# A change to a kernel

A Trainium2 kernel in raw Bass. Each change is traced through the code before it is run; then its result is given, and at the end why.

## The inputs

From the reference program:

~~~python
D_MODEL = 1024
BATCH = 1
SEQ = 256
DEPTH = 2
GRID_W = 64
CTX_LEN = 256
EPS = 1e-6
ROPE_BASE = 10000.0
ATTN_BLOCK = 128
A_HEADS = 4
A_DK = 128
A_DV = 128
A_WIDTH = A_HEADS * A_DK
HGRN_CHUNK = 16
B_HEADS = 4
B_HALF = 64
B_DV = 2 * B_HALF
B_WIDTH = B_HEADS * B_DV
EVEN_IN = 5 * A_WIDTH + 3 * B_WIDTH
C_HEADS = 16
C_KV_HEADS = 4
C_HEAD_DIM = 64
C_WINDOW = 128
ODD_IN = (C_HEADS + 2 * C_KV_HEADS) * C_HEAD_DIM
N_EXPERTS = 16
N_GROUPS = 4
EXPERTS_PER_GROUP = N_EXPERTS // N_GROUPS
TOP_K = 2
D_EXPERT = 1024
MOE_BLOCK = 128
N_EVEN = (DEPTH + 1) // 2
N_ODD = DEPTH // 2
F32 = jnp.float32
DEPTH_2 = 1
F_GROUP_W = 128
F_WIDTH = D_MODEL // 2
F_GROUPS = F_WIDTH // F_GROUP_W
D_INNER = (3 * D_MODEL) // 2
SSD_HEAD_DIM = 64
SSD_HEADS = D_INNER // SSD_HEAD_DIM
SSD_GROUPS = 4
D_STATE = 128
CONV_W = 3
CHUNK = 128
CONV_CH = D_INNER + 2 * SSD_GROUPS * D_STATE
N_BRANCH = 2
P_IN = F_WIDTH + D_INNER + CONV_CH + 2 * SSD_HEADS + N_BRANCH * D_MODEL
EC_FACTOR = 2
def setup_inputs(seed=0):
    out = dict(first_inputs(seed))
    for name, value in second_inputs(seed + 1).items():
        if name != "x":
            out[name + "_2"] = value
    return out
def setup_inputs(seed=0):
    import zlib
    import numpy as np
    out = dict(_drawn_inputs(seed))
    spreads = {}
    factors = {'hgrn_lb_logits': 3.872,
     'hgrn_onorm_g': 3.215,
     'swa_sink': 8.0,
     'norm_ffn_post_2': 4.029,
     'd_skip_2': 2.953}
    for name, (base, spread) in spreads.items():
        noise = np.random.default_rng([zlib.crc32(name.encode()), seed]).standard_normal(out[name].shape)
        drawn = base * np.exp(spread * noise) if base else spread * noise
        out[name] = __import__('jax').numpy.asarray(drawn.astype(out[name].dtype))
    for name, factor in factors.items():
        out[name] = (out[name] * factor).astype(out[name].dtype)
    return out
~~~

## The kernel

This version passes the check below. Parts that the changes do not touch are left out, as marked.

~~~python
import math
import numpy as np
import concourse.bass as bass
from concourse import mybir
P = 128
D = 1024
NS = 5
SLOT = 8 * 512
F32 = mybir.dt.float32
U32 = mybir.dt.uint32
I32 = mybir.dt.int32
F32R = mybir.dt.float32r
# ... lines 13 to 76 left out
        self.sem, self.base, self.step = sem, base, step
    def __call__(self, n):
        return self.sem, self.base + self.step * (n + 1)
class Signals:
    def __init__(self, nc):
        self.nc, self.idle, self.made = nc, {}, 0
    def new(self, name, by, step=1):
        idle = self.idle.setdefault(by, [])
        if idle:
            sem, base = idle.pop(0)
        else:
            self.made += 1
            sem, base = self.nc.alloc_semaphore(f"{name}_{self.made}"), 0
        sig = Sig(sem, base, step)
        sig.by = by
        return sig
# ... lines 93 to 97 left out
        self.eng, self.sem, self.n = eng, sem, 0
# ... lines 99 to 104 left out
    def settle(self, ins):
        self.add(ins)
        self.eng.wait_ge(self.sem, self.n)
class Pieces:
    def __init__(self):
        self.rows, self.at = [], {}
        self.slot, self.use, self.prev, self.order, self.count = [], [], [], [], {"pe": 0, "dve": 0}
    def add(self, key, src, by, k=8, width=512):
        self.at[key] = len(self.rows)
# ... lines 114 to 116 left out
    def place(self, slots, start, end, extra=(), once=(), first=0, going=None):
# ... lines 118 to 135 left out
def program(nc, I, out):
    pe, dve, act, pool, sp = nc.tensor, nc.vector, nc.scalar, nc.gpsimd, nc.sync
    S = Signals(nc)
    vs = Steps(dve, nc.alloc_semaphore("vector_step"))
    gs = Steps(pool, nc.alloc_semaphore("gpsimd_step"))
    met = {e: Steps(e, nc.alloc_semaphore(f"{n}_met")) for e, n in ((pe, "tensor"), (dve, "vector"), (act, "scalar"))}
# ... lines 142 to 152 left out
    def tile(name, words, at, dt=F32, parts=P):
# ... lines 154 to 162 left out
    X = fixed("X", 4 * D).rearrange("p (c d) -> p c d", c=4)
# ... lines 164 to 178 left out
    def bank(i, n=1):
        return PS[:, i * 512:(i + n) * 512]
    def room(name, words, at, dt=F32, parts=P):
# ... lines 182 to 199 left out
    def mm(o, l, r, start, stop, **kw):
        return pe.matmul(o, l, r, start=start, stop=stop, **kw)
    W = Pieces()
# ... lines 203 to 256 left out
    moe2 = len(W.rows)
# ... lines 258 to 264 left out
    end2 = len(W.rows)
    W.place(range(NS), 0, end0)
    W.place(range(NS), end0, end1, extra=(5, 6, 7, 10), first=moe1 + NS)
    W.place(range(3), end1, moe2)
    W.place((), moe2, end2, extra=(3, 4, 8, 11, 9), once=(9,), first=moe2 + 3, going=moe2 - 3)
# ... lines 270 to 275 left out
    def piece(key):
        n = W.at[key]
        s, (_, _, k, width) = W.slot[n], W.rows[n]
        a = ring_t[:, s * SLOT:(s + 1) * SLOT] if s < NS else wide_slots[s]
        return chunked(a[:, 0:k * width], k), n
# ... lines 281 to 285 left out
    def landed(n):
        return landed_sems[W.slot[n]], 16 * (W.use[n] + 1)
    def consumed(n):
        return used(W.order[n])
# ... lines 290 to 307 left out
    def sync_pieces(start, end):
        for n in range(start, end):
            src, by, k, width = W.rows[n]
            before = W.prev[n]
            if before is not None and W.rows[before][1] == "pe":
                sp.wait_ge(*consumed(before))
            elif before is not None:
                sp.wait_ge(*cut_low(last_unit[before]))
            dst, _ = piece(next_key[n])
            sp.dma_start(dst, src).then_inc(landed(n)[0], 16)
    next_key = {n: key for key, n in W.at.items()}
    class Cut:
# ... lines 320 to 337 left out
        def vector(self, i):
            if i >= self.n:
                return
            w, _ = self.weights(i)
# ... lines 342 to 344 left out
        def tensor_T(self, i, outs, parts, q):
# ... lines 346 to 348 left out
            for j, o in enumerate(outs):
                sl = slice(j * P, (j + 1) * P)
# ... lines 351 to 356 left out
        def tensor(self, i, outs, parts, q, first, last):
            h, l = (two(a) for a in self.bufs[i % len(self.bufs)])
            pe.wait_ge(*self.low(self.first + i))
            for o, (th, tl) in zip(outs, parts):
                for c in range(2):
# ... lines 362 to 364 left out
                    end = mm(o, tl(2 * q + c), h[:, c, :], False, e_)
            end.then_inc(self.done.sem, 1)
        def tensor_row(self, i, outs, parts, k):
# ... lines 368 to 373 left out
            for j, o in enumerate(outs):
                end = mm(o, xl, h[:, j, :], False, k == 7)
            end.then_inc(self.done.sem, 1)
# ... lines 377 to 380 left out
    def normed(chunks, shift, scale, U, HT, rs, squares, there=(), mod_there=()):
# ... lines 382 to 390 left out
        def of_bank(t):
            r = groups[t // 4]
            for j in range(2):
                k = 2 * (t % 4) + j
                yield (HT[:, k, 256 * r:256 * r + 256], bank(t)[:, 256 * j:256 * j + 256],
                       MT[:, k, scale + r:scale + r + 1], MT[:, k, shift + r:shift + r + 1])
        class stage:
            def scalar():
                if squares is not None:
                    for s in there:
                        act.wait_ge(*s)
                    for i, c in enumerate(chunks):
                        if i:
                            act.wait_ge(*squared(i - 1))
                        act.activation(squares, X[:, c, :], ACT.Square, accum_out=rs[:, i:i + 1]).then_inc(squared.sem, 1)
                act.wait_ge(*meant(0))
                act.activation(rs[:, 0:n], rs[:, 0:n], ACT.Sqrt).then_inc(rooted.sem, 1)
                act.wait_ge(*inverted(0))
                for i in range(1, n, 2):
                    act.mul(U[:, chunks[i], :], X[:, chunks[i], :], rs[:, i:i + 1]).then_inc(odd_made.sem, 1)
                act.wait_ge(*mod_kept(0))
                for t in range(1, nb, 2):
                    act.wait_ge(*turned(t))
                    for dst, src, by, plus in of_bank(t):
                        ins = act.activation(dst, src, ACT.Identity, bias=plus, scale=by)
                    ins.then_inc(odd.sem, 1)
            def vector_mean():
                if squares is not None:
# ... lines 419 to 422 left out
                dve.tensor_scalar(rs[:, 0:n], rs[:, 0:n], 1.0 / D, EPS, ALU.mult, ALU.add).then_inc(meant.sem, 1)
# ... lines 424 to 426 left out
            def vector_rows():
                dve.wait_ge(*rooted(0))
                dve.reciprocal(rs[:, 0:n], rs[:, 0:n]).then_inc(inverted.sem, 1)
                dve.wait_ge(*inverted(0))
                for i in range(0, n, 2):
                    dve.tensor_scalar(U[:, chunks[i], :], X[:, chunks[i], :], rs[:, i:i + 1], None, ALU.mult).then_inc(even_made.sem, 1)
            def vector_out():
                dve.wait_ge(*mod_kept(0))
                for t in range(0, nb, 2):
                    dve.wait_ge(*turned(t))
                    for dst, src, by, plus in of_bank(t):
                        ins = dve.tensor_scalar(dst, src, by, plus, ALU.mult, ALU.add)
# ... lines 439 to 468 left out
        S.retire(n if squares is not None else 0, squared)
# ... lines 470 to 482 left out
    h4 = lambda a: a.rearrange("p (h t) -> p h t", h=4)
    allc = (0, 1, 2, 3)
    mod_place = [room("mod_place", 1536, at) for at in (9984, 14336, 12032, 12032, 12032, 12032, 19456, 19456)]
    MODS = []
    for tag, half, bias, gains, dst, js in (
# ... lines 488 to 492 left out
        for h in range(2):
            MODS.append((tag, half, bias, gains, dst, js, h))
# ... lines 495 to 507 left out
    def mod_gpsimd(u):
        _, _, bias, gains, _, _, h = MODS[u]
        _, GB, br = mod_tiles(u)
        sl = slice(512 * h, 512 * h + 512)
# ... lines 512 to 522 left out
    def mod_tensor(u):
        tag, half, _, _, _, js, h = MODS[u]
        sums, _, br = mod_tiles(u)
        groups, whole = mod_banks(u)
        for j in js:
            w, n = piece((tag, j, h))
            pe.wait_ge(*landed(n))
            if j == js[0] and u:
                pe.wait_ge(*(mod_taken if u < 6 else mod_done)(u - 1))
            for c in range(8):
                q = c % 4
                last = mm(groups[32 * q:32 * q + 32, :], CP[:, half, c, 10 - 2 * j:42 - 2 * j], w[:, c, :],
                          j == js[0] and c < 4, j == js[-1] and c > 3, skip_group_check=True)
            last.then_inc(used.sem, 1)
            yield
# ... lines 538 to 546 left out
        yield
    def mod_vector(u):
        tag, _, _, _, dst, js, h = MODS[u]
        sums, GB, _ = mod_tiles(u)
        for _ in js:
            yield
        dve.wait_ge(*consumed(W.at[tag, js[-1], h]))
        dve.tensor_copy(sums, mod_banks(u)[0]).then_inc(mod_taken.sem, 1)
        o = MOD[:, 512 * h:512 * h + 512] if dst is None else GB
# ... lines 556 to 558 left out
        yield
    def mod_scalar(u):
        _, _, _, _, dst, js, h = MODS[u]
        _, GB, _ = mod_tiles(u)
        for _ in js:
            yield
        act.wait_ge(*mod_done(u))
        act.dma_start(dst[:, 512 * h:512 * h + 512], GB).then_inc(mod_out.sem, 16)
        yield
    def all_of(g):
        for _ in g:
            pass
    def in_turns(*parts):
        parts = list(parts)
        while parts:
            for g in list(parts):
                for _ in g:
                    break
                else:
                    parts.remove(g)
    c_in, consts_in, x_in = (S.new(n, "sp_q", 16) for n in ("c_in", "consts_in", "x_in"))
# ... lines 580 to 582 left out
    def front_sync():
        for n, name in enumerate(("c", "c_ctx", "c_2", "c_ctx_2")):
            v = I[name] if name in ("c_ctx", "c_ctx_2") else I[name][0]
            sp.dma_start(c_rows[8 * n:8 * n + 8, :], v.rearrange("(a b) -> a b", b=P)).then_inc(c_in.sem, 16)
        sp.dma_start(KC, I["consts"][:, 0:C_KEEP]).then_inc(consts_in.sem, 16)
        sp.dma_start(X[:, 0:2, :], I["x"][0].rearrange("(c p) d -> p c d", p=P)).then_inc(x_in.sem, 16)
        sp.dma_start(X[:, 2:4, :], I["ctx"][0].rearrange("(c p) d -> p c d", p=P)).then_inc(x_in.sem, 16)
        sync_pieces(0, end0)
    def front_tensor():
# ... lines 592 to 596 left out
        for u in range(2):
            all_of(mod_tensor(u))
# ... lines 599 to 604 left out
    def front_vector():
# ... lines 606 to 610 left out
        for half in range(2):
            for r in range(2):
                dve.tensor_copy(CP[:, half, :, 10 + r], CT[:, 16 * half + 8 * r:16 * half + 8 * r + 8]).then_inc(c_set.sem, 1)
        normed0.vector_mean()
        normed0.vector_rows()
        for u in range(2):
            all_of(mod_vector(u))
# ... lines 618 to 636 left out
    Q, FF, FB = (fm(room(n, 2048, 2048 * i)) for i, n in enumerate(("Q", "FF", "FB")))
    V = chunked(room("V", 2048, 6144), 4)
    lv = room("levels", 352, 8192)
    small_top[0] = 8
    lbr, on, lg, lb, oml, t8 = small(128), small(128), small(24), small(8), small(8), small(8)
# ... lines 642 to 661 left out
    def part_scalar(HT, HP, q):
        sl = slice(2 * q, 2 * q + 2)
        act.copy(HP[0][:, sl, :], HT[:, sl, :]).then_inc(part_high.sem, 1)
    def part_vector(HT, HP, q):
        sl = slice(2 * q, 2 * q + 2)
        dve.wait_ge(*part_high(q))
        dve.tensor_tensor(HP[1][:, sl, :], HT[:, sl, :], HP[0][:, sl, :].bitcast(F32), ALU.subtract).then_inc(part_low.sem, 1)
    def project_a_scalar():
# ... lines 670 to 677 left out
        for n in range(3):
# ... lines 679 to 683 left out
            for h in range(4):
                dst = (Q, FF, FB)[n][:, :, h, :]
                ins = act.activation(dst, chunked(bank(4 * (n % 2) + h), 4), ACT.Silu if n == 0 else ACT.Sigmoid)
# ... lines 687 to 694 left out
    def project_a_vector():
# ... lines 696 to 744 left out
        for c in allc:
            dve.tensor_copy(V[:, c, :], bank(4 + c)).then_inc(v_taken.sem, 1)
# ... lines 747 to 780 left out
    for d in range(2):
        recur.append({n: S.new(f"{n}_{d}", by) for by, names in (
            ("dve", ("diff", "weighed", "gathered", "grown", "o_taken", "left", "keyed", "s_taken")),
            ("act", ("end_exp", "exped", "grow_exp", "left_exp", "t_taken", "placed", "assembled")),
            ("pe", ("scored", "o_made", "t_made", "s_made"))) for n in names})
    def chunk_order(d):
        return ((2, 3, 0, 1), (3, 2, 1, 0))[d]
    def hgrn_bank(d, k):
        return bank(3 * d + k % 3)
    def halves(d):
        return (1, 0) if d == 0 else (0, 1)
    def level_bank(d, step, l):
        return hgrn_bank(d, 10 * step + max(l - 1, 0))
    def level_view(a, l):
        return a.rearrange("p (n s b) -> p n s b", s=2, b=64 >> l)
    def level_tiles(d, step, l):
        e2, _, ee, kk, qq, _, _, _ = hgrn_tiles[d]
# ... lines 798 to 800 left out
    def hgrn_vector(d):
        _, lt, _, _, _, A_, tA, Sf = hgrn_tiles[d]
        near_ = near_blocks[d]
        S_, et, R = h4(Sf), ets[d], recur[d]
        end = 127 if d == 0 else 0
        qs, ks = halves(d)
        def take_output(step):
            c = chunk_order(d)[step]
            b = hgrn_bank(d, 10 * step + 8)
# ... lines 810 to 816 left out
        def take_state(step):
            b = hgrn_bank(d, 10 * step + 9)
            dve.wait_ge(*R["s_made"](step))
            if step == 0:
                ins = dve.tensor_copy(Sf, b)
            else:
                dve.wait_ge(*R["end_exp"](step))
                for h in range(4):
                    ins = dve.scalar_tensor_tensor(out=S_[:, h, :], in0=S_[:, h, :], scalar=et[:, h:h + 1],
                                                   in1=h4(b)[:, h, :], op0=ALU.mult, op1=ALU.add)
            ins.then_inc(R["s_taken"].sem, 1)
        for step, c in enumerate(chunk_order(d)):
            Qf = Q[:, c, :, :].rearrange("p h t -> p (h t)")
            kt_, cum = keys_and_sums(d, c)
            yield
            for i in range(10):
# ... lines 833 to 836 left out
                if i < 7:
# ... lines 838 to 845 left out
                    e, _ = level_tiles(d, step, l)
# ... lines 847 to 862 left out
                if 4 <= i:
# ... lines 864 to 868 left out
                    if l == 2:
# ... lines 870 to 872 left out
                        ins = dve.tensor_tensor(h4(near_), h4(b), mask4, ALU.mult)
                    else:
                        dve.wait_ge(*R["gathered"](6 * step + l - 3))
                        ins = dve.copy_predicated(h4(near_), mask4.bitcast(U32), h4(b))
                    ins.then_inc(R["gathered"].sem, 1)
                if i == 7 and step < 3:
                    dve.tensor_tensor(h4(lt), h4(cum)[:, :, end:end + 1].to_broadcast([P, 4, P]), h4(cum),
                                      ALU.subtract).then_inc(R["left"].sem, 1)
                yield
# ... lines 882 to 886 left out
            yield
            yield
            yield
        take_output(3)
    def hgrn_scalar(d):
        _, lt, _, _, _, A_, tA, Sf = hgrn_tiles[d]
        et, R = ets[d], recur[d]
        end = 127 if d == 0 else 0
        qs, ks = halves(d)
        def place_far(step):
            b = h4(level_bank(d, step, 0))
# ... lines 898 to 902 left out
            for at, n in ((0, 64), (0, 32), (64, 32)):
                s_, t_ = slice(at + n * ks, at + n * ks + n), slice(at + n * qs, at + n * qs + n)
                ins = act.copy(h4(A_)[s_, :, t_], b[s_, :, t_])
            ins.then_inc(R["placed"].sem, 1)
        for step, c in enumerate(chunk_order(d)):
            _, cum = keys_and_sums(d, c)
            yield
            for i in range(10):
# ... lines 911 to 918 left out
                if i == 6 and step < 3:
                    if step:
                        act.wait_ge(*R["s_taken"](step - 1))
                    act.activation(et, h4(cum)[:, :, end], ACT.Exp).then_inc(R["end_exp"].sem, 1)
# ... lines 923 to 925 left out
                if i == 8 and step < 3:
                    act.wait_ge(*R["left"](step))
                    act.activation(lt, lt, ACT.Exp).then_inc(R["left_exp"].sem, 1)
                yield
            act.wait_ge(*R["gathered"](6 * step + 5))
            for i in range(4):
                sl = slice(32 * i, 32 * i + 32)
                ins = act.copy(h4(A_)[sl, :, sl], h4(near_blocks[d])[sl, :, :])
            ins.then_inc(R["assembled"].sem, 1)
            yield
            if step == 3:
                return
            yield
            act.wait_ge(*R["t_made"](step))
            act.copy(tA, hgrn_bank(d, 10 * step + 7)).then_inc(R["t_taken"].sem, 1)
            yield
    def hgrn_tensor(d):
# ... lines 943 to 954 stand in the diff
            yield
            for i in range(10):
                if 1 <= i < 9:
                    l = i - 1
                    if l > 4:
                        pe.wait_ge(*R["gathered"](6 * step + l - 5))
                    elif l == 4:
                        pe.wait_ge(*R["placed"](step))
                    elif step and l != 1:
                        pe.wait_ge(*R[("t_taken", "", "o_taken", "s_taken")[l]](step - 1))
# ... lines 965 to 970 left out
                    if l < 2:
                        n = 64 >> l
                        for at in range(0, P, 2 * n):
                            s_, t_ = slice(at + n * ks, at + n * ks + n), slice(at + n * qs, at + n * qs + n)
                            for h in range(4):
                                last = mm(h4(b)[s_, h, t_], h4(kl)[:, h, s_], h4(ql)[:, h, t_], True, True)
                    else:
                        for h in range(4):
                            for j in range(4):
# ... lines 980 to 987 stand in the diff
                pe.wait_ge(*R["gathered"](6 * step + 3))
                pe.wait_ge(*R["keyed"](step))
                for h in range(4):
                    last = pe.transpose(b[:, h, :], h4(lt)[:, h, :], ident)
                last.then_inc(R["t_made"].sem, 1)
                yield
            b = h4(hgrn_bank(d, 10 * step + 8))
            pe.wait_ge(*R["assembled"](step))
            if step:
                pe.wait_ge(*R["grown"](step - 1))
            for h in range(4):
                last = mm(b[:, h, :], h4(A_)[:, h, :], V[:, c, h * P:(h + 1) * P], True, step == 0)
                if step:
                    last = mm(b[:, h, :], h4(level_tiles(d, step, 6)[1])[:, h, :], S_[:, h, :], False, True)
            last.then_inc(R["o_made"].sem, 1)
# ... lines 1003 to 1022 stand in the diff
            pool.memset(hgrn_tiles[d][5], 0.0).then_inc(cleared.sem, 1)
# ... lines 1024 to 1032 stand in the diff
        R = recur[d]
        S.retire(4, R["o_taken"], R["o_made"])
        S.retire(28, R["diff"], R["weighed"], R["exped"])
        S.retire(24, R["gathered"])
        S.retire(32, R["scored"])
        S.retire(4, R["placed"], R["assembled"])
        S.retire(3, R["end_exp"], R["grown"], R["left"], R["keyed"], R["s_taken"], R["grow_exp"], R["left_exp"], R["t_taken"],
                 R["t_made"], R["s_made"])
# ... lines 1041 to 1055 left out
    def onorm_vector():
# ... lines 1057 to 1060 left out
        for c in allc:
            vs.add(dve.tensor_reduce(ss[:, 4 * c:4 * c + 4], h4(squares[c]), AX.X, ALU.add))
# ... lines 1063 to 1067 left out
        for c in allc:
            for h in range(4):
                sl = slice(h * P, (h + 1) * P)
# ... lines 1071 to 1085 left out
    hm = h4
# ... lines 1087 to 1100 left out
    NZ = XROWS // P
    def project_b_gpsimd():
# ... lines 1103 to 1107 left out
        for dst, n in [(XP, n) for n in range(NZ)] + [(YP, n) for n in range(16, NZ)]:
            pool.dma_start(dst[n * P:(n + 1) * P, :].rearrange("p (a b) -> p a b", a=4),
# ... lines 1110 to 1130 left out
    def project_b_vector():
        def rope(dst, i, b):
            dve.wait_ge(*rope_made(i))
            vs.add(dve.tensor_tensor(rope_t, b[:, 0:256], KC[:, C_SIN:C_SIN + 256], ALU.mult))
            vs.settle(dve.tensor_tensor(dst, dst, KC[:, C_COS:C_COS + 256], ALU.mult))
            dve.tensor_tensor(dst, dst, rope_t, ALU.add).then_inc(roped.sem, 1)
# ... lines 1137 to 1171 left out
    def part_vector2(q):
        sl = slice(2 * q, 2 * q + 2)
# ... lines 1174 to 1210 left out
    sts = [small(8) for _ in range(4)]
# ... lines 1212 to 1219 left out
    def staggered_turns(n, *stages):
        for i in range(n + len(stages) - 1):
# ... lines 1222 to 1224 left out
            yield
    def staggered(n, *stages):
        all_of(staggered_turns(n, *stages))
    def diff_tensor():
        def scores(u):
# ... lines 1230 to 1233 left out
            for m in range(2):
                pr = slice(64 * m, 64 * m + 64)
# ... lines 1236 to 1257 left out
    def diff_scalar():
        def exps(u):
            nk, st = keys_of(u // 4)[1], sts[u % 4]
            act.wait_ge(*maxed(u))
            for m in range(2):
                ins = act.activation(Pm[m][u % 4][:, 0:nk], bank(2 * (u % 2) + m)[:, 0:nk], ACT.Exp,
                                     bias=st[:, m:m + 1], scale=0.125, accum_out=st[:, 2 + m:3 + m])
# ... lines 1265 to 1276 left out
    def diff_vector():
# ... lines 1278 to 1299 left out
        def keep(u):
            if u % 4 == 3:
                dve.wait_ge(*valued(u))
                first = inv[:, 2 * u - 6:2 * u + 2].rearrange("p (h m) -> p h m", m=2)[:, :, 0:1]
                dve.tensor_tensor(h4(YB[:, u // 4, :]), h4(bank(6 + u // 4 % 2)), first.to_broadcast([P, 4, P]),
# ... lines 1305 to 1311 left out
        for c in allc:
            vs.add(dve.tensor_reduce(ss[:, 4 * c:4 * c + 4], h4(Pm[0][c]), AX.X, ALU.add))
# ... lines 1314 to 1318 left out
        for c in allc:
            for h in range(4):
                sl = slice(h * P, (h + 1) * P)
# ... lines 1322 to 1358 left out
    def wo_scalar():
# ... lines 1360 to 1365 left out
        for c in allc:
# ... lines 1367 to 1369 left out
            act.activation(SQ, X[:, c, :], ACT.Square, accum_out=XS[:, c:c + 1]).then_inc(x_squared.sem, 1)
    def wo_vector():
        for t in range(8):
            c, j = t // 2, 4 * (t % 2)
            sl = slice(c * P, (c + 1) * P)
# ... lines 1375 to 1382 left out
        for h in range(2):
            for q in range(4):
                cutW.vector(4 * h + q + 2)
            sl = slice(h * 512, h * 512 + 512)
# ... lines 1387 to 1407 left out
    def routed(layer, chunks, BL, zeroed, resume):
# ... lines 1409 to 1421 left out
        aff, sel, o1, o2, t1, t2, pos, blk, tt = (small(N) for _ in range(9))
# ... lines 1423 to 1425 left out
        cnt, inc, exc, ew, oe = (small(16) for _ in range(5))
# ... lines 1427 to 1479 left out
        def route_scalar():
            def rows(ts):
# ... lines 1482 to 1488 left out
            rows(range(2 * nch))
        def first_of_max(dst, val, weights, view, k):
            vs.settle(dve.tensor_reduce(red, view(val), AX.X, ALU.max))
            vs.settle(dve.tensor_tensor(view(dst), view(val), red.unsqueeze(2).to_broadcast([P, nch, k]), ALU.is_equal))
            vs.settle(dve.tensor_tensor(view(dst), view(dst), weights.unsqueeze(1).to_broadcast([P, nch, k]), ALU.mult))
            vs.settle(dve.tensor_reduce(red, view(dst), AX.X, ALU.max))
            vs.settle(dve.tensor_tensor(view(dst), view(dst), red.unsqueeze(2).to_broadcast([P, nch, k]), ALU.is_equal))
# ... lines 1496 to 1571 left out
        if wide:
# ... lines 1573 to 1576 left out
            hid = [room("hid", D, 16384 + D * i) for i in range(2)]
            yo = [room("yo", D, 18432 + D * i) for i in range(2)]
        else:
# ... lines 1580 to 1582 left out
            hid = [room("hid", 512, 4096 + 512 * i) for i in range(2)]
            yo = [room("yo", 512, 5120), tile("yo", 512, CP0)]
        order = (("g", 0), ("g", 1), ("u", 0), ("u", 1), ("d", 0), ("d", 1))
        class Blocks:
            def __init__(self, more):
                tag = f"more_{layer}_" if more else ""
# ... lines 1589 to 1592 left out
                self.xe_in = [new(f"xe_in_{i}", "sp_q" if more else "pool_q", 16) for i in range(2)]
# ... lines 1594 to 1599 left out
                if more:
                    self.piece_in = [new(f"piece_in_{i}", "sp_q", 16) for i in range(NS)]
# ... lines 1602 to 1608 left out
            def __getitem__(self, at):
                m, mt, h = at
                if not self.more:
                    w, n = piece((layer, m, mt, h))
                    return w, landed(n), consumed(n) if not wide else None
# ... lines 1614 to 1616 left out
            def unit(self, i):
                m, j = divmod(i, 24)
                w, there, _ = self[m, "gud"[j // 8], j // 4 % 2]
# ... lines 1620 to 1636 left out
        def wide_turn_scalar(B, t, dst, j):
            act.wait_ge(*B.turned(t))
            act.copy(dst[0][:, j:j + 4, :], chunked(bank(6 + t % 2), 4)).then_inc(B.high.sem, 1)
# ... lines 1640 to 1680 left out
        def wide_silu(B, m):
            act.wait_ge(*B.cut.through(B.first_unit(m, "g") + 7))
            for h in range(2):
                act.activation(hid[m % 2][:, h * 512:h * 512 + 512], bank(h), ACT.Silu).then_inc(B.silu.sem, 1)
        def wide_hidden(B, m):
            dve.wait_ge(*B.cut.through(B.first_unit(m, "u") + 7))
            for h in range(2):
                sl = slice(h * 512, h * 512 + 512)
                dve.wait_ge(*B.silu(2 * m + h))
                dve.tensor_tensor(hid[m % 2][:, sl], hid[m % 2][:, sl], bank(2 + h), ALU.mult).then_inc(B.hidden.sem, 1)
# ... lines 1691 to 1800 left out
        def narrow_pair(B, m, mt, T, b):
            for part in range(2):
                w, there, _ = B[m, mt, part]
# ... lines 1804 to 1830 left out
        def narrow_scalar(B, m):
            i = m % 2
            act.wait_ge(*B[m, "g", 1][2])
            act.activation(hid[i], bank(i), ACT.Silu).then_inc(B.silu.sem, 1)
# ... lines 1835 to 1841 left out
        def narrow_vector(B, m):
# ... lines 1843 to 1845 left out
            dve.tensor_tensor(hid[i], hid[i], bank(2 + i), ALU.mult).then_inc(B.hidden.sem, 1)
# ... lines 1847 to 1895 left out
        def more_sync(m):
            expert = nc.sync.value_load(OE[0:1, m:m + 1], min_val=0, max_val=15)
            if m > 1:
                sp.wait_ge(*(B2.turned(B2.turn_of(m - 2, "x") + 1) if wide else B2.x_turned(m - 2)))
            sp.dma_start(xe[m % 2][0:BL, :], XP[(m + 16) * BL:(m + 17) * BL, :]).then_inc(B2.xe_in[m % 2].sem, 16)
            for k, (mt, h) in enumerate(order):
                if k >= NS:
                    sp.wait_ge(*B2.let_go(m, k - NS))
                elif m:
                    sp.wait_ge(*B2.let_go(m - 1, k if k else NS))
# ... lines 1906 to 1952 left out
        R = [room("row", D, D * i) for i in range(2 * nch)]
# ... lines 1954 to 1979 left out
        def combine_scalar():
# ... lines 1981 to 1984 left out
            for i, c in enumerate(chunks):
# ... lines 1986 to 1988 left out
                act.activation(SQ, X[:, c, :], ACT.Square, accum_out=XS[:, c:c + 1]).then_inc(x_squared.sem, 1)
# ... lines 1990 to 2001 left out
        sp.wait_ge(*row_in[0 if layer else nch - 1](1))
# ... lines 2003 to 2009 left out
    mod_there, _, _ = routed(0, allc, P, xp_zero(2 * NZ - 17), (end0, moe1 + NS))
# ... lines 2011 to 2040 left out
    def qkv_tensor():
# ... lines 2042 to 2054 left out
        for u in range(14):
            w, n = piece(("qkv", u // 4 if u < 8 else 2))
            if u in (0, 4, 8):
                pe.wait_ge(*landed(n))
# ... lines 2059 to 2118 left out
    def window_tensor():
        def scores(p):
            qi, h, g, us = pair_of(p)
# ... lines 2122 to 2126 left out
        def turn(p):
            qi, h, g, us = pair_of(p)
# ... lines 2129 to 2135 left out
        def values(p):
            qi, h, g, us = pair_of(p)
# ... lines 2138 to 2148 left out
    def window_scalar():
        def exps(p):
            qi, h, g, us = pair_of(p)
# ... lines 2152 to 2158 left out
        def take(p):
            qi, h, g, us = pair_of(p)
# ... lines 2161 to 2166 left out
        def keep(p):
            qi, h, g, us = pair_of(p)
# ... lines 2169 to 2172 left out
    def window_vector():
        def biases(p):
            qi, h, g, us = pair_of(p)
# ... lines 2176 to 2185 left out
        def shares(p):
            qi, h, g, us = pair_of(p)
            st = sts[p % 4]
            dve.wait_ge(*exped(us[1]))
# ... lines 2190 to 2193 left out
        def take(p):
            qi, h, g, us = pair_of(p)
            if p % 2:
                dve.wait_ge(*turned(us[1]))
# ... lines 2198 to 2217 left out
    xc = (0, 1)
# ... lines 2219 to 2223 left out
    def owo_tensor():
# ... lines 2225 to 2227 left out
        for h in range(2):
            w, n = piece(("owo", h))
            pe.wait_ge(*landed(n))
# ... lines 2231 to 2234 left out
    def owo_scalar():
        ready_table(ACT.Sqrt)
        for c in xc:
# ... lines 2238 to 2240 left out
            act.activation(SQ, X[:, c, :], ACT.Square, accum_out=XS[:, c:c + 1]).then_inc(x_squared.sem, 1)
    def owo_vector():
# ... lines 2243 to 2245 left out
        for h in range(2):
            sl = slice(h * 512, h * 512 + 512)
            for c in xc:
                k = 2 * h + c
                dve.wait_ge(*(consumed(W.at["owo", h]) if c else projected(h)))
# ... lines 2251 to 2272 left out
    def wide_ring_sync():
# ... lines 2274 to 2276 left out
        sp.wait_ge(*mod_out(5))
# ... lines 2278 to 2290 left out
    def last_norm_scalar():
# ... lines 2292 to 2294 left out
        for i, c in enumerate((2, 3, 0, 1)):
# ... lines 2296 to 2299 left out
            act.activation(SQ, X[:, c, :], ACT.Square, accum_out=rs2[:, c:c + 1]).then_inc(x2_squared.sem, 1)
# ... lines 2301 to 2343 left out
    def conv_tensor():
        def convolve(i):
# ... lines 2346 to 2348 left out
            if i < 4:
                w, n = piece(("xbc", 4))
                if i == 0:
                    pe.wait_ge(*landed(n))
# ... lines 2353 to 2386 left out
        pe.wait_ge(*landed(n))
# ... lines 2388 to 2431 left out
    def conv_vector():
        def mix(i):
# ... lines 2434 to 2436 left out
            rows = [(a[:, 0:256].rearrange("p (r t) -> p r t", r=4), b[:, 0:256].rearrange("p (r t) -> p r t", r=4), 64)]
            if T == 512:
                rows.append((a[:, 256:512].rearrange("p (r t) -> p r t", r=1), b[:, 256:512].rearrange("p (r t) -> p r t", r=1), 256))
            dve.wait_ge(*conv_scaled(i))
            for av, bv, L in rows:
# ... lines 2442 to 2444 left out
            for av, bv, L in rows:
# ... lines 2446 to 2469 left out
        dve.wait_ge(*consumed(W.at["dt", 0]))
# ... lines 2471 to 2499 left out
    STATES = (("to", 0, 2, True), ("to", 1, 3, True), ("to", 0, 3, False), ("to", 1, 2, False), ("from", 0, 0, True),
# ... lines 2501 to 2521 left out
    def states_scalar():
        act.copy(unit_mask, ident)
        act.copy(far_mask, KC[:, C_NF:C_NF + 2 * P])
        for k, (_, d, c, _) in enumerate(STATES[0:2]):
# ... lines 2526 to 2529 left out
        for n in (4, 5):
            _, d, c, _ = STATES[into[n]]
# ... lines 2532 to 2536 left out
    def states_vector():
        def weigh(n):
            _, d, c, _ = STATES[into[n]]
# ... lines 2540 to 2615 left out
    def within_scalar(c):
        for u in range(12):
# ... lines 2618 to 2621 left out
            for hh in range(2):
                for d in range(2):
                    col = c * 48 + d * 24 + 2 * u + hh
                    sl = slice((hh * 2 + d) * P, (hh * 2 + d + 1) * P)
                    ins = act.activation(decay[v % 3][:, sl], bank(v % 3)[:, sl], ACT.Exp, bias=NA[:, col:col + 1])
            ins.then_inc(decay_exped.sem, 1)
    def within_vector(c):
        def weigh(u):
# ... lines 2630 to 2634 left out
            both = dd.rearrange("p (h d t) -> p h d t", h=2, d=2)
            vs.settle(dve.tensor_tensor(two(ww), both[:, :, 0, :], both[:, :, 1, :], ALU.add))
# ... lines 2637 to 2653 left out
    cut_mix = [[room("cut", 1024, at + 1024 * i, F32R) for i in range(2)] for at in (0, 2048, 19968)]
# ... lines 2655 to 2683 left out
    rs = small(8)
# ... lines 2685 to 2715 left out
    def four_there(h, c):
        return consumed(W.at["four", h]) if c else four_made(h)
# ... lines 2718 to 2722 left out
    def mix_tensor():
# ... lines 2724 to 2783 left out
        for h in range(2):
            w, n = piece(("four", h))
            pe.wait_ge(*landed(n))
# ... lines 2787 to 2813 left out
    def mix_scalar():
# ... lines 2815 to 2834 left out
        for c in xc:
# ... lines 2836 to 2838 left out
            act.activation(junk, Y2[:, c, :], ACT.Square, accum_out=rs[:, c:c + 1]).then_inc(y_squared.sem, 1)
        act.wait_ge(*y_scaled(0))
        act.activation(rs[:, 0:2], rs[:, 0:2], ACT.Sqrt).then_inc(y_rooted.sem, 1)
# ... lines 2842 to 2880 left out
        for c in xc:
# ... lines 2882 to 2884 left out
            act.activation(junk_out, SB[:, c, :], ACT.Square, accum_out=rs[:, c:c + 1]).then_inc(out_squared.sem, 1)
        act.wait_ge(*out_scaled(0))
        act.activation(rs[:, 0:2], rs[:, 0:2], ACT.Sqrt).then_inc(out_rooted.sem, 1)
        for c in xc:
# ... lines 2889 to 2891 left out
            act.activation(SQ, X[:, c, :], ACT.Square, accum_out=XS[:, c:c + 1]).then_inc(x_squared.sem, 1)
    def mix_vector():
# ... lines 2894 to 2904 left out
        def norm_y(c):
            dve.scalar_tensor_tensor(out=Y2[:, c, :], in0=Y2[:, c, :], scalar=rs[:, c:c + 1], in1=sn,
# ... lines 2907 to 2915 left out
        dve.tensor_scalar(rs[:, 0:2], rs[:, 0:2], 1.0 / 1536, EPS, ALU.mult, ALU.add).then_inc(y_scaled.sem, 1)
        dve.wait_ge(*y_rooted(0))
        vs.settle(dve.reciprocal(rs[:, 0:2], rs[:, 0:2]))
# ... lines 2919 to 2947 left out
        for j, n in enumerate(GATES):
# ... lines 2949 to 2951 left out
            sl = slice(n % 2 * 512, n % 2 * 512 + 512)
# ... lines 2953 to 2969 left out
        dve.tensor_scalar(rs[:, 0:2], rs[:, 0:2], 1.0 / D, EPS, ALU.mult, ALU.add).then_inc(out_scaled.sem, 1)
        dve.wait_ge(*out_rooted(0))
        vs.settle(dve.reciprocal(rs[:, 0:2], rs[:, 0:2]))
        dve.wait_ge(*gate_spread(0))
        for c in xc:
            vs.settle(dve.scalar_tensor_tensor(out=SB[:, c, :], in0=SB[:, c, :], scalar=rs[:, c:c + 1], in1=bank(0, 2),
# ... lines 2976 to 2989 left out
    rs, rw = small(8), small(256)
# ... lines 2991 to 2996 left out
    HH, HL = chunked(room("H_high", 2 * D, 13312, F32R), 2), [room("H_low", D, at, F32R) for at in (16640, 4096)]
# ... lines 2998 to 3002 left out
    hid = [X[:, 2 + i, :] for i in range(2)]
# ... lines 3004 to 3009 left out
        "logits", "affinity_turned", "places_turned", "xe_made", "sw_turned"))
    shifted, af_made, placed_, picked, sw_made = (S.new(n, "dve") for n in (
        "shifted", "affinities", "places", "picked", "sw_made"))
    ROW_BANKS, XE_BANKS = (1, 2, 3, 7), (0, 4, 5, 6, 1, 2, 3, 7)
    af_exped = S.new("affinity_exped", "act")
    even_taken, odd_taken = S.new("even_taken", "dve"), S.new("odd_taken", "act")
    a3 = two(af)
    after_mix = met[pe].n
    norm3 = normed(xc, 6, 8, H, HT2, XS, None)
    def choice_gpsimd():
        after_meeting(pool, after_mix)
        pool.memset(rw, 0.0).then_inc(rw_set.sem, 1)
        pool.wait_ge(*rw_set(0))
        pool.dma_start(chunked(rw, 8)[:, :, 0:16], I["w_router_2"][0].rearrange("(c p) e -> p c e", p=P)).then_inc(rw_in.sem, 16)
# ... lines 3024 to 3030 stand in the diff
            pe.wait_ge(*s)
        for k in range(8):
            q = k % 4
            last = mm(bank(0)[32 * q:32 * q + 32, 0:256], chunked(rw, 8)[:, k, :], HT2[:, k, :], k < 4, k > 3, skip_group_check=True)
        last.then_inc(parts_made.sem, 1)
        for t in range(4):
# ... lines 3037 to 3088 left out
    def choice_vector():
# ... lines 3090 to 3119 left out
        for t in range(4):
            c, g = divmod(t, 2)
            sl = slice(512 * g, 512 * g + 512)
# ... lines 3123 to 3150 left out
    ye_taken, summed = S.new("ye_taken", "act"), S.new("tokens_summed", "pe")
    gate_spread, gate_taken = S.new("gate_spread", "pe"), S.new("gate_taken", "dve")
    f_squared, f_scaled, f_rooted = S.new("f_squared", "act"), S.new("f_scaled", "dve"), S.new("f_rooted", "act")
    finished, out_stored = S.new("finished", "dve"), S.new("out_stored", "act_q", 16)
    def experts_tensor():
        def pair(b, T, g, j, mt):
            for part in range(2):
                both = [piece((2, 4 * g + k, mt, part)) for k in (j, j + 1)]
                for _, n in both:
# ... lines 3160 to 3165 stand in the diff
                            last = mm(bank(b + h)[32 * k:32 * k + 32, :], T[:, c, first:first + 32],
                                      w[:, i, 512 * h:512 * h + 512], c == 0, c == 7)
                            if i == 3 and h:
                                last.then_inc(used.sem, 1)
        for h in range(2):
            last = mm(bank(h), ident[0:12, 10:11].to_broadcast([12, P]), MOD[:, h * 512:h * 512 + 512], True, True)
        last.then_inc(gate_spread.sem, 1)
        for g in range(4):
# ... lines 3174 to 3182 left out
            for h in range(2):
                pe.wait_ge(*hidden(2 * g + h))
                for k in range(4):
                    last = pe.transpose(bank(6 + h)[:, k * P:(k + 1) * P], hid[i][:, h * 512 + k * P:h * 512 + (k + 1) * P], ident)
                last.then_inc(h_turned.sem, 1)
            pe.wait_ge(*h_taken(2 * g + 1))
            for j in (0, 2):
                pair(4, hidT[i], g, j, "d")
            if g == 0:
                pe.wait_ge(*gate_taken(0))
            for h in range(2):
# ... lines 3194 to 3200 stand in the diff
                act.wait_ge(*consumed(W.at[2, 4 * g + 3, "g", 1]))
                act.activation(hid[g % 2][:, h * 512:h * 512 + 512], bank(4 + h), ACT.Silu).then_inc(silu_.sem, 1)
            for h in range(2):
# ... lines 3204 to 3214 stand in the diff
            act.wait_ge(*finished(c))
            act.dma_start(out[0, c * P:(c + 1) * P, :], X[:, c, :]).then_inc(out_stored.sem, 16)
        act.wait_ge(*out_stored(1))
    def experts_vector():
        dve.wait_ge(*gate_spread(0))
        dve.tensor_copy(gate_row, bank(0, 2)).then_inc(gate_taken.sem, 1)
        for g in range(4):
            i = g % 2
            for h in range(2):
                t, sl = 2 * g + h, slice(h * 512, h * 512 + 512)
                dve.wait_ge(*consumed(W.at[2, 4 * g + 3, "u", 1]))
                dve.wait_ge(*silu_(t))
                dve.tensor_tensor(hid[i][:, sl], hid[i][:, sl], bank(6 + h), ALU.mult).then_inc(hidden.sem, 1)
# ... lines 3228 to 3234 stand in the diff
        dve.wait_ge(*gate_taken(0))
        for c in xc:
            vs.settle(dve.scalar_tensor_tensor(out=F2[:, c, :], in0=bank(2 * c, 2), scalar=rs[:, c:c + 1], in1=gate_row,
                                               op0=ALU.mult, op1=ALU.mult))
            dve.tensor_tensor(X[:, c, :], X[:, c, :], F2[:, c, :], ALU.add).then_inc(finished.sem, 1)
    experts_tensor()
# ... lines 3241 to 3261 left out
~~~

## The check

Each version is built for the chip and then run in the instruction-level simulator with its race detector on. The run must end, and the outputs must be finite and agree with the reference within bounds. A version can fail by a data race, a semaphore race, a deadlock, NaN or inf, wrong values, a read of memory that it has not written, or a refusal by the build. The simulator fills memory that was never written with NaN and refuses most reads of bytes that still belong to an earlier tile. The race detector takes semaphore waits and drains, with what follows from them, as order. Queue order serves between TensorE's matmuls and transposes, except in the row-tile case below; on another engine it does not order a compute instruction's write after an earlier compute instruction's read, whatever the distance. It also counts as data races, when nothing orders them, two engines on one PSUM bank and 32-partition quadrant, reads included; two matmuls from different row tiles of one tiling mode into one bank and quadrant; and two Pool instructions in which different Q7 cores both read or both write the same 16 partitions, the cores being counted from each operand's start partition. A wait on an engine's compute instruction covers its earlier compute instructions. Most reads of SBUF or PSUM bytes last written under another tensor's name are refused, padding included.

## Change 1, to the kernel above

~~~diff
--- before.py
+++ after.py
@@ -943,12 +943,6 @@
         _, lt, _, _, _, A_, tA, Sf = hgrn_tiles[d]
         S_, R = h4(Sf), recur[d]
         qs, ks = halves(d)
-        def make_state(step):
-            b = h4(hgrn_bank(d, 10 * step + 9))
-            pe.wait_ge(*R["t_taken"](step))
-            for h in range(4):
-                last = mm(b[:, h, :], h4(tA)[:, h, :], V[:, chunk_order(d)[step], h * P:(h + 1) * P], True, True)
-            last.then_inc(R["s_made"].sem, 1)
         for step, c in enumerate(chunk_order(d)):
             Qf = Q[:, c, :, :].rearrange("p h t -> p (h t)")
             kt_, _ = keys_and_sums(d, c)
@@ -980,8 +974,6 @@
                                 sl = slice(32 * j, 32 * j + 32)
                                 last = mm(b[sl, 32 * h:32 * h + 32], h4(kl)[:, h, sl], h4(ql)[:, h, sl], True, True)
                     last.then_inc(R["scored"].sem, 1)
-                if step and i == 1:
-                    make_state(step - 1)
                 yield
             if step < 3:
                 b = h4(hgrn_bank(d, 10 * step + 7))
@@ -1003,20 +995,17 @@
             yield
             if step == 3:
                 return
+            b = h4(hgrn_bank(d, 10 * step + 9))
+            pe.wait_ge(*R["t_taken"](step))
+            for h in range(4):
+                last = mm(b[:, h, :], h4(tA)[:, h, :], V[:, c, h * P:(h + 1) * P], True, True)
+            last.then_inc(R["s_made"].sem, 1)
             yield
-    def mods(one, us, at=None):
-        t = 0
+    def mods(one, us, turns=1):
         for u in us:
-            work = one(u)
-            left = True
-            while left:
-                if at is None or t % 14 in at:
-                    left = next(work, "end") != "end"
-                    if not left:
-                        break
-                t += 1
-                yield
-    BESIDE_LEVELS = (2, 3, 4, 5, 6, 7)
+            for _ in one(u):
+                for _ in range(turns):
+                    yield
     def hgrn_gpsimd():
         after_meeting(pool, 1)
         for d in range(2):
@@ -1024,9 +1013,9 @@
         for u in range(2, 6):
             mod_gpsimd(u)
     hgrn_gpsimd()
-    in_turns(hgrn_tensor(0), hgrn_tensor(1), mods(mod_tensor, range(2, 6), at=BESIDE_LEVELS))
-    in_turns(hgrn_vector(0), hgrn_vector(1), mods(mod_vector, range(2, 6), at=BESIDE_LEVELS))
-    in_turns(hgrn_scalar(0), hgrn_scalar(1), mods(mod_scalar, range(2, 6), at=BESIDE_LEVELS))
+    in_turns(hgrn_tensor(0), hgrn_tensor(1), mods(mod_tensor, range(2, 6), turns=2))
+    in_turns(hgrn_vector(0), hgrn_vector(1), mods(mod_vector, range(2, 6), turns=2))
+    in_turns(hgrn_scalar(0), hgrn_scalar(1), mods(mod_scalar, range(2, 6), turns=2))
     for eng in (pe, act, dve):
         meet(eng)
     for d in range(2):
@@ -3024,7 +3013,14 @@
     def choice_sync():
         sync_pieces(moe2, moe2 + 3)
         after_meeting(sp, after_mix)
-        sync_pieces(moe2 + 3, end2)
+        sync_pieces(moe2 + 3, end2 - 2)
+        for half in range(2):
+            for n in (end2 - 2, end2 - 1):
+                if half == 0:
+                    sp.wait_ge(*consumed(W.prev[n]))
+                dst, _ = piece(next_key[n])
+                sl = slice(2 * half, 2 * half + 2)
+                sp.dma_start(dst[:, sl, :], W.rows[n][0][:, sl, :]).then_inc(landed(n)[0], 16)
     def choice_tensor():
         pe.wait_ge(*rw_in(0))
         for s in norm3.ready:
@@ -3160,6 +3156,9 @@
                     pe.wait_ge(*landed(n))
                 for i in range(4):
                     c = 4 * part + i
+                    if i == 2 and both[1][1] == end2 - 1:
+                        for _, n in both:
+                            pe.wait_ge(landed(n)[0], landed(n)[1] + 16)
                     for h in range(2):
                         for k, (w, _) in zip((j, j + 1), both):
                             first = 32 * k if mt == "d" else 32 * (4 * g + k)
@@ -3194,7 +3193,8 @@
                 pe.wait_ge(*ye_taken(2 * g + h))
                 for c in xc:
                     last = mm(bank(2 * c + h), SWT[:, g, c * P:(c + 1) * P], YE[:, g, h * 512:h * 512 + 512], g == 0, g == 3)
-        last.then_inc(summed.sem, 1)
+                    if g == 3:
+                        last.then_inc(summed.sem, 1)
     def experts_scalar():
         for g in range(4):
             for h in range(2):
@@ -3204,11 +3204,12 @@
                 act.wait_ge(*consumed(W.at[2, 4 * g + 3, "d", 1]))
                 act.copy(YE[:, g, h * 512:h * 512 + 512], bank(4 + h)).then_inc(ye_taken.sem, 1)
         ready_table(ACT.Sqrt)
-        act.wait_ge(*summed(0))
-        for c in xc:
-            if c:
-                act.wait_ge(*f_squared(0))
-            act.activation(hid[0], bank(2 * c, 2), ACT.Square, accum_out=rs[:, c:c + 1]).then_inc(f_squared.sem, 1)
+        for h in range(2):
+            for c in xc:
+                k = 2 * h + c
+                act.wait_ge(*summed(k))
+                act.activation(hid[c][:, h * 512:h * 512 + 512], bank(2 * c + h), ACT.Square,
+                               accum_out=rs[:, k:k + 1]).then_inc(f_squared.sem, 1)
         act.wait_ge(*f_scaled(0))
         act.activation(rs[:, 0:2], rs[:, 0:2], ACT.Sqrt).then_inc(f_rooted.sem, 1)
         for c in xc:
@@ -3228,7 +3229,8 @@
             for h in range(2):
                 dve.wait_ge(*h_turned(2 * g + h))
                 dve.tensor_copy(hidT[i][:, 4 * h:4 * h + 4, :], chunked(bank(6 + h), 4)).then_inc(h_taken.sem, 1)
-        dve.wait_ge(*f_squared(1))
+        dve.wait_ge(*f_squared(3))
+        vs.settle(dve.tensor_tensor(rs[:, 0:2], rs[:, 0:2], rs[:, 2:4], ALU.add))
         dve.tensor_scalar(rs[:, 0:2], rs[:, 0:2], 1.0 / D, EPS, ALU.mult, ALU.add).then_inc(f_scaled.sem, 1)
         dve.wait_ge(*f_rooted(0))
         vs.settle(dve.reciprocal(rs[:, 0:2], rs[:, 0:2]))
~~~

### Trace

1. Hunks in order.
 - `hgrn_tensor`: `make_state` goes. Its matmuls move from turn i = 1 of the next step to the end of the same step. Touches bank k = 10·step+9, `tA`, `V`, `t_taken`, `s_made`.
 - `mods`: pacing changes from `at=BESIDE_LEVELS` to one segment every two rounds, on tensor, vector and scalar. Touches issue order only.
 - `choice_sync`: the last two pieces, `end2 - 2` and `end2 - 1`, are each loaded by two DMAs of two chunks. Touches two ring slots and their `landed_sems`.
 - `pair`: an extra wait at `i == 2` for `landed + 16`.
 - `experts_tensor`: `summed` rises four times, not once.
 - `experts_scalar` / `experts_vector`: four half-row squares into `rs[:, 0:4]`, then an add of column pairs. Touches banks 0–3, `hid[0]`, `hid[1]`, `rs`, `f_squared`.

2. State matmul banks. `hgrn_bank` is `3 * d + k % 3`, and for step s, k = 10s+9 gives bank s mod 3. The earlier user of that bank in the step is k = 10s+6, level 7. For s = 0 both are bank 0 of the direction. Could level 7 still be being read? The tensor has waited on `R["assembled"](step)`, and scalar reaches that only after `gathered(6 * step + 5)`, the vector's last take of level 7. Closed.

3. Next use of the state bank: in step s+1, level 3 has k = 10(s+1)+2, again s mod 3. The line `("t_taken", "", "o_taken", "s_taken")[l]` makes level 3 wait for `s_taken(step-1)`. Levels 0 and 1 use (s+1) mod 3 and level 2 uses (s+2) mod 3, so issuing the state earlier than these collides with none. For s = 1 the state is in bank 1, levels 0 and 1 in bank 2, level 2 in bank 0, level 3 in bank 1 after its wait. For s = 2 the state is in bank 2 and the last step begins in bank 0. Step 3 returns before the new lines, so `s_made` still counts 3, as `S.retire(3, ... R["s_made"])` expects.

4. Does the tensor now block on something it must itself produce later? `t_taken(step)` comes from `act.copy(tA, ...)`, which waits `t_made(step)`, issued by the tensor two turns earlier. Tensor turns per step are 1 + 10 + 1 + 1 + 1 = 14; scalar turns are 1 + 10 + 1 + 1 + 1 = 14. The state sits in turn 13 and scalar's copy in its turn 13. In a round the order is d = 0, d = 1, mods on all three engines, so scalar's d = 0 copy stands ahead of that round's mod wait. No cycle appears. `tA` is rewritten in the next step after `t_made(step+1)`, which the tensor raises after these matmuls; TensorE matmuls complete in program order. Closed.

5. Pacing of mods. `mod_vector` and `mod_scalar` have len(js)+1 segments, and `mod_tensor` shows len(js) plus a final yield. All three get `turns=2`, so corresponding segments remain in the same round: with n pieces, the last segment of the first unit comes in round 2n, and the next unit starts at round 2n+2. A unit's vector segment waits `consumed(W.at[tag, js[-1], h])`, issued two rounds earlier; its scalar segment waits `mod_done(u)` from the same round's vector segment. Lines 538 to 546 and 556 to 558 are left out, but their order inside a unit is untouched. A tensor segment waiting for `mod_taken` of the same round faces vector work of d = 0 and d = 1 that stands before it and depends on tensor work also before it. No cycle is found in the printed lines. Banks are shared with neither direction as far as `3 * d + k % 3` shows for 0–5; `mod_banks` is left out and unchanged.

6. Half squares. `k = 2 * h + c`, and tensor raises `summed` in the order h = 0: c = 0, 1; h = 1: c = 0, 1, so `summed(k)` is that very matmul. Bank `2 * c + h` is read as 0, 2, 1, 3 while TensorE goes on to another bank. Banks differ, so no PSUM collision. Closed.

7. `hid[c]` as the dump. `hid[1]` was last read by the g = 3 transposes, `hid[0]` by those of g = 2. Both precede the g = 3 sums on TensorE, which `summed` covers. The four writes are disjoint: two tiles, two halves. `rs` is `small(8)`, so column 3 exists. The vector waits `f_squared(3)`, the fourth increment, then adds 0:2 and 2:4 and settles before the scale. Both operands are SBUF with the same start partition. The Sqrt then acts after `f_scaled(0)`. Arithmetic closes: the two half-row sums give the full sum over D.

8. Split loads. For both pieces, `w[:, i, 512 * h:...]` with i below 4 makes each piece four chunks, so `slice(2 * half, 2 * half + 2)` covers 0:2 and 2:4. Every byte is written once, and the slot's former reader is waited through `consumed(W.prev[n])` in the first pass; the second pass follows on SP. Lines 258 to 264 are left out; the use of `end2 - 1` in `pair` fits k = 14, 15 of the last "d" part.

9. The semaphore of the split. `landed(n)` is `landed_sems[W.slot[n]], 16 * (W.use[n] + 1)`. Call the slot's value before the load b = 16·use. The DMAs are issued as: half 0 of `end2 - 2`, half 0 of `end2 - 1`, half 1 of `end2 - 2`, half 1 of `end2 - 1`. Both halves of one piece do `.then_inc(landed(n)[0], 16)` on the same semaphore. The tensor first does `pe.wait_ge(*landed(n))`, for b+16, and reads chunks 0 and 1; at i == 2 it waits for b+32.

10. Is half 1 held back until half 0 has landed, or until the tensor has passed its first wait? The only SP wait in the loop is under `if half == 0`, and it concerns the slot's previous piece. Nothing between the two DMAs of a piece waits on `landed`. So both are in flight at once, each able to supply increments toward b+16.

11. Does issue from one queue order their completion? The Trainium skill's DMA page says a DMA's 16 increments come from engines that finish independently, and that with two DMAs in flight on one semaphore, a wait for the first's total can pass on the second's early completions, with stale partitions read. Eight increments of half 0 and eight of half 1 satisfy b+16 while part of chunks 0 and 1 is missing. The last wait, b+32, is sound; the first is not.

12. Does the rest of the kernel wait at partial totals of shared DMA semaphores? The printed waits on several-DMA signals are `out_stored(1)` after two stores, which is the whole, and `mod_out(5)`, `row_in[...](1)`, whose issue sites are only partly printed. Loads in flight elsewhere have one semaphore per slot: `xe_in` for i in two, `piece_in` for NS. None of these closes step 10.

13. Weighing. The hgrn move, the pacing and the squares hold on the printed lines. The partial wait on `landed(n)` for the last two pieces is reachable by different increments, from half 0 or half 1, on every build; it is also an unordered read of chunks 0 and 1, but the ambiguity is in the semaphore itself. A simulator that treats one queue's DMAs as finishing in order could let it through. The forecast is a semaphore race at the first wait of the last `pair`.

Verdict before the run: it fails with a semaphore race (chance of passing: 31 in 100).

### Result

The version failed with a semaphore race.

~~~text
SemaphoreRace: PE (I-22921) waits for semaphore $105 piece_landed_0 >= 1008, which can be met by SP (I-21763) (incremented it to 1008) and also by SP (I-21766) (incremented it to 1024): on hardware the wait may pass after either.
~~~

## Trying a fix

Steps 9 to 11 found it: $105, `piece_landed_0`, is the slot of `end2 - 2`; I-21763 is its half 0, I-21766 its half 1, and 1008 is b+16. A second half can be given a count apart from its first half's; an SP wait between halves would serialise the loads.

~~~diff
--- before.py
+++ after.py
@@ -3002,4 +3002,5 @@
     ROW_BANKS, XE_BANKS = (1, 2, 3, 7), (0, 4, 5, 6, 1, 2, 3, 7)
     af_exped = S.new("affinity_exped", "act")
+    rest_in = [S.new(f"rest_in_{i}", "sp_q", 16) for i in range(2)]
     even_taken, odd_taken = S.new("even_taken", "dve"), S.new("odd_taken", "act")
     a3 = two(af)
@@ -3021,5 +3022,6 @@
                 dst, _ = piece(next_key[n])
                 sl = slice(2 * half, 2 * half + 2)
-                sp.dma_start(dst[:, sl, :], W.rows[n][0][:, sl, :]).then_inc(landed(n)[0], 16)
+                there = rest_in[n - end2 + 2].sem if half else landed(n)[0]
+                sp.dma_start(dst[:, sl, :], W.rows[n][0][:, sl, :]).then_inc(there, 16)
     def choice_tensor():
         pe.wait_ge(*rw_in(0))
@@ -3158,6 +3160,6 @@
                     c = 4 * part + i
                     if i == 2 and both[1][1] == end2 - 1:
-                        for _, n in both:
-                            pe.wait_ge(landed(n)[0], landed(n)[1] + 16)
+                        for s in rest_in:
+                            pe.wait_ge(*s(0))
                     for h in range(2):
                         for k, (w, _) in zip((j, j + 1), both):
~~~

Each slot semaphore now receives only half 0, and each `rest_in` signal only one half 1, so both waits count a complete DMA. The issue order and the split remain. `S.new` may hand back a retired semaphore with its base, but SP issues these DMAs after `after_meeting(sp, after_mix)`, which likely orders its old waits. The remaining risks are that reuse, a semaphore shortage, or a second fault in the moved state matmuls or the half squares that this message hid. Chance of passing: 82 in 100.

The patched version passed the check.

The run confirms the cause: with the second halves on their own signals the semaphore race is gone. The patch cures the fault; it was not run on a chip. The forecast's "Each slot semaphore now receives only half 0" is too wide: it holds for the loads of the last two pieces, while earlier pieces still raise their slots' semaphores whole. The patch keeps the issue order and every part of the change, and takes two more signals. That a reused semaphore would be safe for them rests on `after_meeting` and `S.retire`, whose lines are left out; the pass does not bear it out, since no `sp_q` signal is retired before them.

## Why change 1 failed

The rule is in the message and, for the chip, in the Trainium skill's DMA page: increments of two DMAs in flight on one semaphore can add up to the first one's total with data missing. PE could then read stale bytes in chunks 0 and 1, so the result could be wrong on a chip too; it was not run there. Before the change each piece was one `sp.dma_start`, which kept the full count unambiguous.

The trace in hindsight. The forecast was right, for the right cause. Steps 9 to 11 decided it. Step 12 is false where it says "Loads in flight elsewhere have one semaphore per slot": `x_in` takes two loads and `c_in` four; their waits are not printed. Steps 5 and 8 leaned in part on left-out lines, on `mod_banks` and the piece order. Step 8's "k = 14, 15" names the experts `4 * g + k`; `k` itself is 2 and 3 in that call of `pair`. Step 13 names the wrong wait where it says "the first wait of the last `pair`": that call begins with the waits for its part 0 pieces, and the race is at the first wait of part 1, for `end2 - 2`. The patched version keeps the state move, the pacing and the half squares, so its pass settles those doubts for the simulator only.

To carry over. When several DMAs raise one semaphore and a wait counts only some of them, check that each of the others is ordered after that wait or after the increments that it counts. A DMA that is ordered after neither, such as the second half of a split load, needs a semaphore other than the one so awaited, or such an order, or a wait that counts the whole total. Issue order on one queue does not make a partial total mean that the first part has landed.
